# A change to a kernel

A Trainium2 kernel in raw Bass. Each change is traced through the code before it is run; then its result is given, and at the end why.

## The inputs

From the reference program:

~~~python
D_MODEL = 1024
BATCH = 1
SEQ = 1024
DEPTH = 1
CTX_LEN = 256
GRID_W = 64
D_MIX = D_MODEL
GLA_WIDTH = D_MIX // 2
CONV_WIDTH = D_MIX // 4
POOL_WIDTH = D_MIX - GLA_WIDTH - CONV_WIDTH
GLA_HEADS = 4
GLA_DV = GLA_WIDTH // GLA_HEADS
GLA_DK = GLA_DV // 2
GLA_KEY_WIDTH = GLA_HEADS * GLA_DK
GATE_RANK = 16
GATE_TAU = 16.0
CHUNK = 64
CONV_K = 3
CONV_HEADS = 4
POOL_WINDOWS = (2, 4, 8, 16)
POOL_GROUP = POOL_WIDTH // len(POOL_WINDOWS)
D_FF = 4 * D_MODEL
N_MOD = 6
EPS = 1e-6
Q_OFF = 0
K_OFF = Q_OFF + GLA_KEY_WIDTH
V_OFF = K_OFF + GLA_KEY_WIDTH
G_OFF = V_OFF + GLA_WIDTH
R_OFF = G_OFF + 2 * GATE_RANK
CB_OFF = R_OFF + GLA_WIDTH
CC_OFF = CB_OFF + CONV_WIDTH
CH_OFF = CC_OFF + CONV_WIDTH
P_OFF = CH_OFF + CONV_WIDTH
IN_COLS = P_OFF + POOL_WIDTH
kernel_name = 'hybrid_gla_conv_pool_dit_trunk'
_drawn_inputs = setup_inputs
def setup_inputs(seed: int = 0) -> dict:
    key = jax.random.key(seed)
    ks = jax.random.split(key, 20)
    f32 = jnp.float32
    nrm = lambda k, shape, s: jax.random.normal(k, shape, f32) * s
    return {
        'x': nrm(ks[0], (BATCH, SEQ, D_MODEL), 1.0),
        'c': nrm(ks[1], (BATCH, D_MODEL), 1.0),
        'ctx': nrm(ks[2], (BATCH, CTX_LEN, D_MODEL), 1.0),
        'c_ctx': nrm(ks[3], (D_MODEL,), 1.0),
        'w_mod': nrm(ks[4], (DEPTH, D_MODEL, N_MOD * D_MODEL), 0.5 * D_MODEL ** -0.5),
        'b_mod': nrm(ks[5], (DEPTH, N_MOD * D_MODEL), 0.02),
        'norm1_w': 1.0 + nrm(ks[6], (DEPTH, D_MODEL), 0.02),
        'norm2_w': 1.0 + nrm(ks[7], (DEPTH, D_MODEL), 0.02),
        'w_in': nrm(ks[8], (DEPTH, D_MODEL, IN_COLS), D_MODEL ** -0.5),
        'gla_gate_w': nrm(ks[9], (DEPTH, 2, GATE_RANK, GLA_KEY_WIDTH), GATE_RANK ** -0.5),
        'gla_gate_b': jax.random.uniform(ks[10], (DEPTH, 2, GLA_KEY_WIDTH), f32, 1.0, 5.0),
        'gla_norm_w': 1.0 + nrm(ks[11], (DEPTH, GLA_DV), 0.02),
        'conv_w': nrm(ks[12], (DEPTH, CONV_K, CONV_WIDTH), CONV_K ** -0.5),
        'pool_w': nrm(ks[13], (DEPTH, len(POOL_WINDOWS), POOL_GROUP, POOL_GROUP), POOL_GROUP ** -0.5),
        'pool_scale': 1.0 + nrm(ks[14], (DEPTH, POOL_WIDTH), 0.02),
        'w_out': nrm(ks[15], (DEPTH, D_MIX, D_MODEL), D_MIX ** -0.5),
        'w_mlp1': nrm(ks[16], (DEPTH, D_MODEL, D_FF), D_MODEL ** -0.5),
        'w_mlp2': nrm(ks[17], (DEPTH, D_FF, D_MODEL), D_FF ** -0.5),
        'final_norm_w': 1.0 + nrm(ks[18], (D_MODEL,), 0.02),
    }
def setup_inputs(seed=0):
    import zlib
    import numpy as np
    out = dict(_drawn_inputs(seed))
    spreads = {}
    factors = {'norm1_w': 6.302,
     'norm2_w': 41.263,
     'gla_gate_w': 2.749,
     'gla_norm_w': 64.0,
     'pool_scale': 64.0,
     'final_norm_w': 8.427,
     'ctx': 5.58,
     'c_ctx': 8.0,
     'gla_gate_b': 3.481}
    for name, (base, spread) in spreads.items():
        noise = np.random.default_rng([zlib.crc32(name.encode()), seed]).standard_normal(out[name].shape)
        drawn = base * np.exp(spread * noise) if base else spread * noise
        out[name] = __import__('jax').numpy.asarray(drawn.astype(out[name].dtype))
    for name, factor in factors.items():
        out[name] = (out[name] * factor).astype(out[name].dtype)
    return out
~~~

## The kernel

This version passes the check below. Parts that the changes do not touch are left out, as marked.

~~~python
from contextlib import ExitStack
import concourse.bass as bass
from concourse import mybir
F32 = mybir.dt.float32
F32R = mybir.dt.float32r
U8 = mybir.dt.uint8
U32 = mybir.dt.uint32
ALU = mybir.AluOpType
ACT = mybir.ActivationFunctionType
P = 128
D = 1024
KT = D // P
N = 1024
NC = 256
NA = N + NC
HALF = 512
HEADS, DK, DV = 4, 64, 128
CH = 64
NCH = N // CH
TT = N // P
SEG = 64
NSEG = N // SEG
PADW = SEG + 16
WINDOWS = (2, 4, 8, 16)
# ... lines 25 to 29 left out
KIB = 1024
# ... lines 31 to 45 left out
def put_all(first, step, *jobs):
    for n, job in enumerate(jobs):
        put((first + step * n) // KT, (first + step * n) % KT, *job)
for _h in range(HEADS):
    for _i, _s in enumerate((2, 5, 7)):
# ... lines 51 to 72 left out
    put(11, 5 + 2 * _i, "pl", 1, _i)
IN_GATES = ((0, 1), (2, 3, 4), (5, 6, 7), (8, 9, 10))
MOD_SLOT = {41 + 5 * _i // 2: 11 + _i for _i in range(21)}
for _g, _q in enumerate((27, 53, 73, 93)):
    put(_q // 8, _q % 8, "md", _g)
for _jobs in PLAN.values():
# ... lines 79 to 84 stand in the diff
OUT_DVE = 5
OUT_ORDER = (0, 1, 5, 2, 3, 6, 4, 7)
BANKED = ("vt", "kt", "kc", "cs", "u", "A", "ns", "pl", "md")
SMALL = [(_name, _j) for _j in range(KT // 2) for _name in ("rows", "turn")]
for _t in range(NPROJ):
    for _s in range(KT):
        SMALL += [job for job in PLAN.get((_t, _s), ()) if job[0] in BANKED]
S_OF = {job: s for s, job in enumerate(SMALL)}
COLS = {}
_at = 0
for _name, _w in (("cc", 2 * KT), ("bmod", 6 * KT), ("n1", KT), ("n2", KT), ("fw", KT), ("gb", 4),
                  ("gnw", 1), ("cw", 6), ("ps", 2), ("eps", 1), ("one", 1),
                  ("ident", P), ("ones", P), ("inv", 2 * SEG), ("maskf", P), ("maskb", P), ("pw", 2 * P)):
# ... lines 98 to 101 left out
def hybrid_trunk(nc, wstream, wg_in, wm1, wm2, xt, ct, small_in, gw_in, out):
    ctx = ExitStack()
    with ctx:
        cursor = [(nc.sbuf_base + 63) // 64 * 64]
        def at(name, shape, dt, offset):
            return nc.alloc_sbuf_tensor_at(name, shape, dt, offset=offset)
        def area(nbytes):
            start = cursor[0]
            cursor[0] += (nbytes + 31) // 32 * 32
            assert cursor[0] <= nc.sbuf_usable_end, cursor
            return start
        raw = at("raw", [P, 2, KT, P], F32, area(8 * KIB))
        w_hi = at("w_hi", [P, 2, KT, P], F32R, area(8 * KIB))
        w_lo = at("w_lo", [P, 2, KT, P], F32R, area(8 * KIB))
        HA = area(64 * KIB)
        a_hi = at("a_hi", [P, KT, N], F32R, HA)
        a_lo = at("a_lo", [P, KT, N], F32R, HA + 32 * KIB)
        wmod = at("wmod", [P, KT // 2, KT, HALF], F32, HA)
        small = at("small", [P, NSMALL], F32, area(NSMALL * 4))
        def col(name, rows=P):
            a, b = COLS[name]
            return small[0:rows, a:b]
        def one_col(name, i, rows=slice(0, P)):
            return small[rows, COLS[name][0] + i:COLS[name][0] + i + 1]
        ident, ones = col("ident"), col("ones")
        silu_c = at("silu_c", [P, 2 * KT], F32, area(64))
        csig = at("csig", [P, 2 * KT], F32, area(64))
        ab1 = at("ab1", [P, KT, 4], F32, area(KT * 16))
# ... lines 130 to 138 left out
        EARLY = area(4 * KIB)
        gw = at("gw", [P, HEADS, P], F32, EARLY)
        gw_parts = at("gw_parts", [P, HEADS, P], F32R, EARLY)
        gmask = at("gmask", [P, NA], U8, EARLY + 2 * KIB)
        a_f = at("a_f", [P, 4, P], F32, EARLY)
        a_b = at("a_b", [P, 4, P], F32, EARLY + 2 * KIB)
        VCT1 = area(2 * KIB)
        vct1 = at("vct1", [P, HEADS * DV], F32, VCT1)
        a_sum = at("a_sum", [P, 4, P], F32, VCT1)
        ZB = area(16 * KIB)
        ZC = area(16 * KIB)
        ZA = area(16 * KIB)
        ZD = area(8 * KIB)
        ZE = area(16 * KIB)
        ZT = area(16 * KIB)
        ZF = cursor[0]
        assert nc.sbuf_usable_end - ZF >= 18 * KIB, nc.sbuf_usable_end - ZF
        xs = at("xs", [P, KT, NA], F32, ZB)
# ... lines 157 to 163 stand in the diff
        vtok = at("vtok", [P, TT, HEADS * DV], F32, ZC)
        ku = at("ku", [P, HEADS, N], F32, ZA)
        t1 = at("t1", [P, NA], F32, ZD)
        ktok = at("ktok", [P, 2, TT, P], F32, ZD)
        vtmp = at("vtmp", [P, NA], F32, ZE)
        mbuf = at("mbuf", [P, 2, N], F32, ZE + 8 * KIB)
        vct0 = at("vct0", [P, HEADS * DV], F32, ZE + 5 * KIB)
        ypool = at("ypool", [P, 2, N], F32, ZE)
        yconv = at("yconv", [P, 2, N], F32, ZE + 8 * KIB)
        tst = at("tst", [P, 2, NCH, DV], F32, ZT)
        zsb = at("zsb", [P, NA], F32R, ZF)
        kctok = at("kctok", [P, HEADS, 2, P], F32, ZF)
        kuc = at("kuc", [P, HEADS, NC], F32, ZF + 9 * KIB)
        macc = at("macc", [P, N], F32, ZF + 5 * KIB)
        t2 = at("t2", [P, NA], F32, ZF + 13 * KIB)
        gw_hi = at("gw_hi", [P, HEADS, P], F32R, ZF + 13 * KIB)
        upad = at("upad", [P, NSEG, PADW], F32, ZF)
        cpad = at("cpad", [P, NSEG, PADW], F32, ZF + 13 * KIB)
        zpad = at("zpad", [P, NSEG, SEG + 2], F32, ZF)
        rsig = at("rsig", [P, N], F32, ZF + 5 * KIB)
        sqo = at("sqo", [P, N], F32, ZF + 10 * KIB)
        rso = at("rso", [P, N], F32, ZF + 14 * KIB)
        early_hi = at("early_hi", [P, 2, N], F32R, ZA)
        early_lo = at("early_lo", [P, 2, N], F32R, ZA + 8 * KIB)
        X = at("X", [P, KT, N], F32, ZB)
        h_hi = at("h_hi", [P, KT, N], F32R, ZA)
        h_lo = at("h_lo", [P, KT, N], F32R, ZA + 32 * KIB)
        ZG = ZA + 64 * KIB
        assert nc.sbuf_usable_end - ZG >= 10 * KIB
        sq2 = at("sq2", [P, N], F32, ZG)
        acc2 = at("acc2", [P, N], F32, ZG + 4 * KIB)
        rs2 = at("rs2", [P, N], F32, ZG)
        xg = at("xg", [P, KT, N], F32, ZA + 32 * KIB)
# ... lines 197 to 199 left out
        sm = ctx.enter_context(nc.psum_tensor("sm", [P, 2, HALF], F32))
        def sem(name):
            return ctx.enter_context(nc.semaphore(name))
# ... lines 203 to 209 left out
        wmod_loaded = [sem(f"wmod_loaded{j}") for j in range(KT // 2)]
# ... lines 211 to 219 left out
        hi_made = sem("hi_made")
        split_done = sem("split_done")
        tile_done = sem("tile_done")
        main_free = [sem("main_free0"), sem("main_free1")]
        ctx_free = [sem("ctx_free0"), sem("ctx_free1")]
        small_done = sem("small_done")
# ... lines 226 to 231 stand in the diff
        rs1_made = sem("rs1_made")
        x_scaled_pool = sem("x_scaled_pool")
        h1_made = sem("h1_made")
        h1_hi = sem("h1_hi")
        h1_lo = sem("h1_lo")
        gate_min = sem("gate_min")
# ... lines 238 to 278 left out
        def chain(eng, s):
            count = [0]
            def link(ins):
                count[0] += 1
                ins.then_inc(s, 1)
                eng.wait_ge(s, count[0])
            return link
# ... lines 286 to 289 left out
        def small_freed(s):
            return small_free[s % 2], s // 2 + 1
# ... lines 292 to 304 left out
            return (yconv[:, k - 4, :] if k < 6 else ypool[:, k - 6, :]), (lambda ap: ap)
        def mix_parts(k):
            n = MIX_ORDER.index(k)
            return (early_hi[:, n, :], early_lo[:, n, :]) if n < 2 else (a_hi[:, k, :], a_lo[:, k, :])
        block = ctx.enter_context(nc.Block())
        @block.sync
        def _(sp):
            sp.dma_start(small[:, 0:NFIRST], small_in[:, 0:NFIRST]).then_inc(small_in_done, 16)
            def load_wmod(j):
                sp.dma_start(wmod[:, j, :, :].rearrange("p k c -> p (k c)"), wm1[j]).then_inc(wmod_loaded[j], 16)
            def load_tile(t):
                if t >= 2:
                    sp.wait_ge(split_done, t - 1)
                sp.dma_start(raw[:, t % 2, :, :].rearrange("p k c -> p (k c)"), wstream[t]).then_inc(raw_loaded[t % 2], 16)
            def load_mod(n):
# ... lines 320 to 334 stand in the diff
            for t in range(1, 4):
                load_tile(t)
            sp.wait_ge(h1_lo, KT)
            slot = {n: KT * (j + 1) + 1 for j, part in enumerate(IN_GATES) for n in part}
            slot.update({n: q for q, n in MOD_SLOT.items()})
# ... lines 340 to 343 left out
            sp.wait_ge(o_done, 2 * HEADS)
            sp.dma_start(X[:, 0:4, :], xt[0:4].rearrange("k p n -> p k n")).then_inc(x2_loaded[0], 16)
            load_tile(T_OUT + 2)
            sp.wait_ge(lo_made, KT)
            sp.dma_start(X[:, 4:8, :], xt[4:8].rearrange("k p n -> p k n")).then_inc(x2_loaded[1], 16)
            load_tile(T_OUT + 3)
            with sp.Fori(T_OUT // 2 + 2, NSTREAM // 2) as i:
                for b in range(2):
                    sp.wait_ge(split_done, i * 2 + (b - 1))
                    sp.dma_start(raw[:, b, :, :].rearrange("p k c -> p (k c)"),
                                 wstream[bass.ds(i * 2 + b, 1)].rearrange("a p c -> p (a c)")).then_inc(raw_loaded[b], 16)
            for half in range(2):
                cols = slice(half * HALF, (half + 1) * HALF)
                for k in OUT_ORDER:
                    if k < OUT_DVE:
                        sp.wait_ge(out_made, half * OUT_DVE + k + 1)
                    else:
                        sp.wait_ge(out_made_act, half * (KT - OUT_DVE) + k - OUT_DVE + 1)
                    sp.dma_start(out[k][:, cols], X[:, k, cols]).then_inc(out_stored, 16)
            sp.wait_ge(out_stored, 16 * 2 * KT)
# ... lines 364 to 369 stand in the diff
            pool.wait_ge(wg_loaded, 16)
            hi, lo = wg_parts[:, :, 0:2 * RANK], wg_parts[:, :, 2 * RANK:4 * RANK]
            link(pool.tensor_scalar(hi, wg[:, :, :], 1.0, None, ALU.mult))
            pool.tensor_tensor(lo, wg[:, :, :], hi.bitcast(F32), ALU.subtract).then_inc(wg_split, 1)
            def split(b, n, linked):
                pool.tensor_tensor(w_hi[:, b, :, :], raw[:, b, :, :], ones.unsqueeze(1).broadcast_to([P, KT, P]),
                                   ALU.mult).then_inc(linked, 1)
# ... lines 377 to 379 left out
            for t in range(NPROJ):
# ... lines 381 to 384 left out
                if PROJ[t] == "P0":
                    pool.wait_ge(small_done, S_OF[("cs", 1)] + 1)
# ... lines 387 to 390 left out
                if t >= 2 and PROJ[t - 2] in ("P0", "P1"):
# ... lines 392 to 396 left out
                    link(pool.tensor_tensor(y, y, small[:, a:a + SEG].unsqueeze(1).broadcast_to([P, NSEG, SEG]), ALU.mult))
# ... lines 398 to 401 left out
                if t == 0:
                    pool.wait_ge(rs1_made, 1)
                    for k in range(NORM1_DVE, KT):
                        pool.tensor_tensor(xs[:, k, :], xs[:, k, :], rs1[:, :], ALU.mult).then_inc(x_scaled_pool, 1)
# ... lines 406 to 419 left out
            def scale_blocks(half):
                cols = slice(half * HALF, (half + 1) * HALF)
                pool.wait_ge(rs2_made, half + 1)
                for k in H2_POOL[half]:
                    pool.wait_ge(xg_made, xg_count(k, half))
                    pool.tensor_tensor(xg[:, k, cols], xg[:, k, cols], rs2[:, cols], ALU.mult).then_inc(h2_scaled_pool, 1)
# ... lines 426 to 432 left out
            for half in range(2):
                cols = slice(half * HALF, (half + 1) * HALF)
                pool.wait_ge(rs3_made, half + 1)
                for k in range(OUT_DVE, KT):
                    pool.tensor_tensor(X[:, k, cols], X[:, k, cols], rs2[:, cols], ALU.mult).then_inc(out_scaled, 1)
        @block.tensor
        def _(pe):
# ... lines 440 to 443 left out
            def product(bank, slot, parts, order=range(KT), ready=None, after=None):
                for n, k in enumerate(order):
                    if ready is not None:
                        ready(n, k)
                    first, last = n == 0, n == KT - 1
# ... lines 449 to 453 left out
                    if after is not None and not last:
                        after(k)
                ins.then_inc(tile_done, 1)
            def half_product(bank, slot, parts, half, order=range(KT), ready=None, within=None):
                for n, k in enumerate(order):
# ... lines 459 to 468 left out
            def squares_summed(acc_made, nth, s_out, half):
                pe.wait_ge(acc_made, KT + half)
                cols = slice(half * HALF, (half + 1) * HALF)
                pe.matmul(sm[:, half, :], ones, acc2[:, cols], start=True, stop=False)
                pe.wait_ge(sq_last, 2 * nth + half + 1)
                pe.matmul(sm[:, half, :], ones, sq2[:, cols], start=False, stop=True).then_inc(s_out, 1)
            def context_product(m, w_h, w_l, rows):
                for k in range(KT):
                    for w, x, begin, end in ((w_h, c_hi, k == 0, False), (w_h, c_lo, False, False),
                                             (w_l, c_hi, False, k == KT - 1)):
                        ins = pe.matmul(ob[0:rows, (m % 2) * HALF:(m % 2) * HALF + NC], w(k), x[:, k, :],
                                        start=begin, stop=end)
                return ins
            def modulation_rows(j):
                s = S_OF[("rows", j)]
                if s >= 2:
# ... lines 485 to 492 stand in the diff
                if s >= 2:
# ... lines 494 to 506 stand in the diff
                    pe.matmul(main[:, 1, half * HALF:(half + 1) * HALF], ones, squares[:, half * HALF:(half + 1) * HALF],
# ... lines 508 to 513 stand in the diff
                pe.wait_ge(*small_freed(s - 2))
                return s % 2
            def v_to_tokens(h, i):
                b = begin_small(("vt", h, i))
                m = M_OF[f"V{h}"]
                pe.wait_ge(*main_freed(m))
                pe.wait_ge(*ctx_freed(m))
                for q in range(4 if i < 2 else 2):
                    ins = pe.transpose(sm[:, b, q * P:(q + 1) * P], vtmp[:, (4 * i + q) * P:(4 * i + q + 1) * P], ident)
                ins.then_inc(small_done, 1)
            def k_to_tokens(h, i):
                b = begin_small(("kt", h, i))
                pe.wait_ge(*main_freed(M_OF[f"K{h // 2}"]))
                for q in range(4):
                    ins = pe.transpose(sm[:, b, q * P:(q + 1) * P], ku[:, h, (4 * i + q) * P:(4 * i + q + 1) * P], ident)
                ins.then_inc(small_done, 1)
            def kc_to_tokens(p):
                b = begin_small(("kc", p))
                pe.wait_ge(*ctx_freed(M_OF[f"K{p}"]))
                for hh in range(2):
                    for q in range(2):
                        ins = pe.transpose(sm[:, b, (2 * hh + q) * P:(2 * hh + q + 1) * P],
                                           kuc[:, 2 * p + hh, q * P:(q + 1) * P], ident)
                ins.then_inc(small_done, 1)
            def context_state(p):
                b = begin_small(("cs", p))
                pe.wait_ge(*small_freed(S_OF[("kc", p)]))
                pe.wait_ge(*small_freed(S_OF[("vt", 3, 2)]))
                for hh in range(2):
                    h = 2 * p + hh
                    for q, v in enumerate((vct0, vct1)):
                        ins = pe.matmul(sm[:, b, hh * DV:(hh + 1) * DV], kctok[:, h, q, :], v[:, h * DV:(h + 1) * DV],
                                        start=(q == 0), stop=(q == 1))
                ins.then_inc(small_done, 1)
            def updates(h, n):
                b = begin_small(("u", h, n))
                for i in range(2):
                    pe.wait_ge(*small_freed(S_OF[("kt", h, i)]))
                    pe.wait_ge(*small_freed(S_OF[("vt", 3, i)]))
                rows = slice((n % 2) * CH, (n % 2 + 1) * CH)
# ... lines 554 to 556 left out
                ins.then_inc(small_done, 1)
            def scores(h, i, d):
                b = begin_small(("A", h, i, d))
                rows = slice(d * DK, (d + 1) * DK)
# ... lines 561 to 564 left out
                ins.then_inc(small_done, 1)
# ... lines 566 to 582 left out
            def head_sums(h, i):
                b = begin_small(("ns", h, i))
                pe.wait_ge(sqo_made, h + 1)
                pe.matmul(sm[:, b, :], ones, sqo[:, i * HALF:(i + 1) * HALF], start=True, stop=True).then_inc(small_done, 1)
            def pool_product(i, half):
# ... lines 588 to 591 left out
                pe.matmul(sm[:, b, :], small[:, a:a + P], ypool[:, i, half * HALF:(half + 1) * HALF],
                          start=True, stop=True).then_inc(small_done, 1)
            def mod_product(g):
# ... lines 595 to 598 left out
                ins.then_inc(small_done, 1)
            jobs = {"vt": v_to_tokens, "kt": k_to_tokens, "kc": kc_to_tokens, "cs": context_state, "u": updates,
                    "A": scores, "O": outputs, "ns": head_sums, "pl": pool_product, "md": mod_product}
            def gate_products(j):
# ... lines 603 to 610 left out
                pe.matmul(ob[:, (m % 2) * HALF:(m % 2) * HALF + NC], gw_parts[:, j, :], zsb[:, N:NA], start=True, stop=True)
# ... lines 612 to 615 left out
            def first_products(k):
                pe.wait_ge(h1_lo, k + 1)
                begin, end = k == 0, k == KT - 1
                def both(m, rows, w, x, c, b, e):
                    for half in range(2):
                        pe.matmul(main[rows, m, half * HALF:(half + 1) * HALF], w,
                                  x[:, k, half * HALF:(half + 1) * HALF], start=b, stop=e)
                    return pe.matmul(ob[rows, m * HALF:m * HALF + NC], w, c[:, k, :], start=b, stop=e)
                steps = [lambda: both(0, slice(0, 4 * RANK), wg_parts[:, k, :], a_hi, c_hi, begin, end),
                         lambda: both(0, slice(0, 2 * RANK), wg_parts[:, k, 0:2 * RANK], a_lo, c_lo, False, False)]
                for step in reversed(steps) if end else steps:
                    ins = step()
                if end:
                    ins.then_inc(tile_done, 1)
                for w, x, c, b, e in ((w_hi, a_hi, c_hi, begin, False), (w_hi, a_lo, c_lo, False, False),
                                      (w_lo, a_hi, c_hi, False, end)):
# ... lines 632 to 647 stand in the diff
                m = M_OF[name]
                pe.wait_ge(split_done, t + 1)
                if m <= M_OF["K1"]:
                    pe.wait_ge(*ctx_freed(m - 2))
                    context_product(m, lambda k: w_hi[:, t % 2, k, :], lambda k: w_lo[:, t % 2, k, :], P)
                pe.wait_ge(*main_freed(m - 2))
# ... lines 654 to 715 left out
        def _(act):
            act.preload_act_table_set("natural_log_exp_and_others")
            link = chain(act, act_chain)
            def rsqrt(dst, src, width, s_out, free=None):
                ins = act.activation(dst, src, ACT.Ln, bias=col("eps"), scale=1.0 / width)
                if free is None:
                    link(ins)
# ... lines 723 to 725 left out
                ins = act.activation(dst, dst, ACT.Exp, scale=-0.5)
                return ins if s_out is None else ins.then_inc(s_out, 1)
            act.wait_ge(small_in_done, 16)
            act.activation(csig[:, :], col("cc"), ACT.Exp, scale=-1.0).then_inc(c_exp, 1)
            act.wait_ge(ctx_loaded, 16)
            def copy_rows(j):
                s = S_OF[("rows", j)]
# ... lines 733 to 751 stand in the diff
                if k in (0, 2):
                    copy_rows(2 + k // 2)
                if k == 4:
                    act.wait_ge(gw_loaded, 16)
                    act.activation(gw_parts[0:64, :, :], gw[0:64, :, :], ACT.Copy)
                    act.activation(gw_parts[96:128, :, :], gw[96:128, :, :], ACT.Copy)
                    act.activation(gw_hi[64:96, :, :], gw[64:96, :, :], ACT.Copy).then_inc(gw_rounded, 1)
            def v_to_tokens(h, i):
                s = S_OF[("vt", h, i)]
                act.wait_ge(small_done, s + 1)
                if i < 2:
                    act.activation(vtok[:, 4 * i:4 * i + 4, h * DV:(h + 1) * DV],
                                   sm[:, s % 2, :].rearrange("p (t e) -> p t e", t=4), ACT.Copy).then_inc(small_free[s % 2], 1)
                else:
                    act.activation(vct0[:, h * DV:(h + 1) * DV], sm[:, s % 2, 0:DV], ACT.Copy)
                    act.activation(vct1[:, h * DV:(h + 1) * DV], sm[:, s % 2, DV:2 * DV], ACT.Copy).then_inc(small_free[s % 2], 1)
            def k_to_tokens(h, i):
                s = S_OF[("kt", h, i)]
                act.wait_ge(small_done, s + 1)
                act.activation(ktok[:, h % 2, 4 * i:4 * i + 4, :], sm[:, s % 2, :].rearrange("p (t e) -> p t e", t=4),
                               ACT.Copy).then_inc(small_free[s % 2], 1)
            def kc_to_tokens(p):
                s = S_OF[("kc", p)]
                act.wait_ge(small_done, s + 1)
                act.activation(kctok[:, 2 * p:2 * p + 2, :, :], sm[:, s % 2, :].rearrange("p (h q e) -> p h q e", h=2, q=2),
                               ACT.Copy).then_inc(small_free[s % 2], 1)
            def updates(h, n):
                s = S_OF[("u", h, n)]
                if n == 0:
                    act.wait_ge(*small_freed(S_OF[("cs", h // 2)]))
# ... lines 782 to 784 left out
                    act.activation(tst[DK:P, h % 2, NCH - 1, :], state[DK:P, h, :], ACT.Copy)
                act.wait_ge(small_done, s + 1)
                src = sm[:, s % 2, :].rearrange("p (q e) -> p q e", q=4)
                c = chunks_of(n)
                a, b = (0, 3) if c[-1] == NCH - 1 else (0, 4)
                act.activation(tst[0:DK, h % 2, c[a] + 1:c[b - 1] + 2:2, :], src[0:DK, a:b], ACT.Copy)
                a, b = (1, 4) if c[0] == 0 else (0, 4)
                act.activation(tst[DK:P, h % 2, c[a] - 1:c[b - 1]:2, :], src[DK:P, a:b], ACT.Copy).then_inc(small_free[s % 2], 1)
            def decay_states(h, i):
                act.wait_ge(states_made, 2 * (NCH - 1) * (h + 1))
                for n in range(8 * i, 8 * i + 8):
                    ins = act.activation(tst[:, h % 2, n, :], tst[:, h % 2, n, :], ACT.Copy, scale=decay[:, h, n:n + 1])
# ... lines 797 to 804 left out
            def head_sums(h, i):
                s = S_OF[("ns", h, i)]
                act.wait_ge(small_done, s + 1)
                half = slice(i * HALF, (i + 1) * HALF)
                rsqrt(rso[:, half], sm[:, s % 2, :], DV, rso_made, small_freed(s))
            def pool_product(i, half):
                s = S_OF[("pl", i, half)]
                act.wait_ge(small_done, s + 1)
                act.activation(ypool[:, i, half * HALF:(half + 1) * HALF], sm[:, s % 2, :], ACT.Copy,
                               scale=one_col("ps", i)).then_inc(small_free[s % 2], 1)
            jobs = {"vt": v_to_tokens, "kt": k_to_tokens, "kc": kc_to_tokens, "u": updates, "mx": decay_states, "O": outputs,
# ... lines 816 to 822 stand in the diff
                if h >= 1:
                    act.wait_ge(small_done, S_OF[("vt", h - 1, 2)] + 1)
                act.activation(vtmp[:, N:NA], ob[:, (m % 2) * HALF:(m % 2) * HALF + NC], ACT.Copy).then_inc(ctx_free[m % 2], 1)
                if h == 0:
                    act.wait_ge(z_copied, 1)
                    act.activation(zsb[64:96, :], zsb[0:32, :].bitcast(F32), ACT.Copy).then_inc(z_copied, 1)
                act.activation(vtmp[:, 0:N], main[:, m % 2, :], ACT.Copy).then_inc(main_free[m % 2], 1)
            def gates(j):
                m = M_OF[f"g{j}"]
                act.wait_ge(gate_min, j + 1)
                act.activation(t2[:, 0:N], main[:, m % 2, :], ACT.Abs, bias=one_col("gb", j)).then_inc(main_free[m % 2], 1)
                act.activation(t2[:, N:NA], ob[:, (m % 2) * HALF:(m % 2) * HALF + NC], ACT.Abs,
                               bias=one_col("gb", j)).then_inc(ctx_free[m % 2], 1)
                act.wait_ge(*main_freed(m))
                act.wait_ge(*ctx_freed(m))
                link(act.activation(t2[:, :], t2[:, :], ACT.Exp, scale=-1.0))
                act.activation(t2[:, :], t2[:, :], ACT.Ln, bias=col("one")).then_inc(gate_log, 1)
            def decays(j):
                act.wait_ge(gate_dif, j + 1)
                act.activation(decay[:, j, :], t2[:, CH - 1:N:CH], ACT.Exp, scale=1.0 / TAU)
                link(act.activation(qe[:, j, :], ku[:, j, :], ACT.Exp, scale=-1.0 / TAU))
                act.activation(ku[:, j, :], ku[:, j, :], ACT.Exp, scale=1.0 / TAU)
                act.activation(kuc[:, j, :], kuc[:, j, :], ACT.Exp, scale=1.0 / TAU).then_inc(gate_exp, 1)
            def after_p(i, m):
# ... lines 847 to 849 left out
                act.activation(upad[:, :, 9:9 + SEG], main[:, m % 2, :].rearrange("p (s t) -> p s t", t=SEG),
                               ACT.Copy).then_inc(main_free[m % 2], 1)
            def after_cc(i, m):
# ... lines 853 to 855 left out
                act.activation(zpad[:, :, 1:1 + SEG], main[:, m % 2, :].rearrange("p (s t) -> p s t", t=SEG),
                               ACT.Copy).then_inc(main_free[m % 2], 1)
            def after_r(h, m):
# ... lines 859 to 863 left out
                act.activation(rsig[:, :], rsig[:, :], ACT.Ln, bias=col("one")).then_inc(r_log, 1)
# ... lines 865 to 884 left out
            for n, k in enumerate(MIX_ORDER):
# ... lines 886 to 894 left out
                act.activation(shape(mix_parts(k)[0]), src, ACT.Copy).then_inc(mix_hi, 1)
            def residual_squares(m0, acc_made, sq_made, nth, sums_done, rs_made, between, after):
                def square(i, b):
# ... lines 898 to 901 left out
                    if nth == 0:
                        act.activation(xg[:, bass.ds(i * 2 + b, 1), :], xk, ACT.Copy,
                                       scale=gain2[:, bass.ds(i * 2 + b, 1)]).then_inc(xg_made, 1)
# ... lines 905 to 910 left out
                def scale_half(k, half):
                    if nth == 0:
                        cols = slice(half * HALF, (half + 1) * HALF)
                        act.activation(xg[:, k, cols], X[:, k, cols], ACT.Copy, scale=gain2[:, k:k + 1]).then_inc(xg_made, 1)
# ... lines 915 to 935 left out
            def high(half, k):
# ... lines 937 to 941 left out
                act.activation(h_hi[:, k, cols], xg[:, k, cols], ACT.Identity, bias=mods[:, 1, k:k + 1]).then_inc(hid_hi, 1)
# ... lines 943 to 965 left out
            def scale_out(half):
                cols = slice(half * HALF, (half + 1) * HALF)
                for k in range(OUT_DVE, KT):
                    act.wait_ge(out_scaled, half * (KT - OUT_DVE) + k - OUT_DVE + 1)
                    act.activation(X[:, k, cols], X[:, k, cols], ACT.Copy, scale=one_col("fw", k)).then_inc(out_made_act, 1)
            residual_squares(M_MLP + (2 * NFC - 1) * KT, acc3_made, sq3_made, 1, sums3_done, rs3_made,
                             lambda: scale_out(0), lambda: None)
            scale_out(1)
        @block.vector
        def _(dve):
            link = chain(dve, dve_chain)
            tt, ts, stt = dve.tensor_tensor, dve.tensor_scalar, dve.scalar_tensor_tensor
# ... lines 978 to 984 stand in the diff
                for q in range(2):
                    i = 2 * j + q
                    ts(ab1[:, i, 0:2], sm[:, s % 2, 4 * q:4 * q + 2], one_col("bmod", i), None, ALU.add)
                    ins = ts(ab1[:, i, 2:4], sm[:, s % 2, 4 * q + 2:4 * q + 4], one_col("bmod", KT + i), 1.0, ALU.add, ALU.add)
# ... lines 989 to 995 stand in the diff
                    ins = dve.tensor_copy(acc1[:, :], sq1[:, 0, :])
                else:
# ... lines 998 to 1028 stand in the diff
            dve.wait_ge(tile_done, 1)
            dve.tensor_copy(zsb[96:128, 0:N], main[32:64, 0, :])
            dve.tensor_copy(zsb[96:128, N:NA], ob[32:64, 0:NC])
            dve.wait_ge(z_copied, 1)
            tt(zsb[32:64, 0:N], main[0:32, 0, :], zsb[0:32, 0:N].bitcast(F32), ALU.subtract).then_inc(main_free[0], 1)
            tt(zsb[32:64, N:NA], ob[0:32, 0:NC], zsb[0:32, N:NA].bitcast(F32), ALU.subtract).then_inc(ctx_free[0], 1)
            def context_state(p):
                s = S_OF[("cs", p)]
                dve.wait_ge(small_done, s + 1)
                dve.tensor_copy(state[:, 2 * p:2 * p + 2, :], sm[:, s % 2, 0:2 * DV].rearrange("p (h e) -> p h e", h=2)).then_inc(small_free[s % 2], 1)
                dve.wait_ge(*small_freed(s))
            def chain_states(h, part):
                if part == 0:
                    for i in (2, 3):
                        dve.wait_ge(*small_freed(S_OF[("u", h, i)]))
                steps = (NCH - 1) // 3
                for q in range(steps * part, steps * (part + 1)):
                    for d, (c, step) in enumerate(((q, 1), (NCH - 1 - q, -1))):
                        rows = slice(d * DK, (d + 1) * DK)
# ... lines 1048 to 1050 left out
                        stt(out=tst[rows, h % 2, c + step, :], in0=tst[rows, h % 2, c, :], scalar=decay[rows, h, c:c + 1],
                            in1=tst[rows, h % 2, c + step, :], op0=ALU.mult, op1=ALU.add).then_inc(states_made, 1)
            def scores(h, i, d):
                s = S_OF[("A", h, i, d)]
                dve.wait_ge(small_done, s + 1)
                dve.wait_ge(masks_loaded, 16)
                dst, mask = ((a_f, "maskf"), (a_b, "maskb"))[d]
                dve.copy_predicated(dst[:, :, :], col(mask).bitcast(U32).unsqueeze(1).broadcast_to([P, 4, P]),
                                    sm[:, s % 2, :].rearrange("p (t q) -> p t q", t=4)).then_inc(small_free[s % 2], 1)
                dve.wait_ge(*small_freed(s))
                if d == 1:
                    if 2 * h + i >= 1:
                        dve.wait_ge(o_done, 2 * h + i)
                    tt(a_sum[:, :, :], a_f[:, :, :], a_b[:, :, :], ALU.add).then_inc(a_ready, 1)
                    dve.wait_ge(a_ready, 2 * h + i + 1)
            def head_sums(h, i):
                if i == 1:
                    dve.wait_ge(rso_made, 2 * (h + 1))
                    tt(y_gla(h), by_tile(ob[:, :]), by_tile(rso[:, :]), ALU.mult).then_inc(y_normed, 1)
                    dve.wait_ge(y_normed, h + 1)
            def mod_product(g):
                s = S_OF[("md", g)]
                dve.wait_ge(small_done, s + 1)
                a = COLS["bmod"][0] + (2 + g) * KT
                tt(mods[:, g, :], sm[:, s % 2, 0:KT], small[:, a:a + KT], ALU.add).then_inc(small_free[s % 2], 1)
# ... lines 1076 to 1079 left out
            def gates(j):
# ... lines 1081 to 1099 left out
                tt(kuc[b, j, :], t2[b, N:NA], t1[b, N:NA], ALU.subtract).then_inc(gate_dif, 1)
                dve.wait_ge(gate_dif, j + 1)
            def add_modulation(n):
                g, k = n // KT, n % KT
                dve.wait_ge(mbuf_loaded[n % 2], 16 * (n // 2 + 1))
                if k == 0:
                    if g >= 1:
                        dve.wait_ge(small_done, S_OF[("md", g - 1)] + 1)
# ... lines 1108 to 1129 left out
            def after_p(i, m):
# ... lines 1131 to 1139 left out
                for r in range(2):
                    rows, w = slice(64 * r, 64 * r + 64), WINDOWS[2 * i + r]
                    last = tt(y[rows], cpad[rows, :, 8 + w // 2:8 + w // 2 + SEG], cpad[rows, :, 8 - w // 2:8 - w // 2 + SEG],
                              ALU.subtract)
                last.then_inc(summed, 1)
            def after_ch(i, m):
                dve.wait_ge(*main_freed(M_OF[f"CC{i}"]))
                z = zpad[:, :, 1:1 + SEG]
                tt(z, z, main[:, m % 2, :].rearrange("p (s t) -> p s t", t=SEG), ALU.mult).then_inc(main_free[m % 2], 1)
# ... lines 1149 to 1154 left out
            def after_cb(i, m):
                tt(yconv[:, i, :], main[:, m % 2, :], yconv[:, i, :], ALU.mult).then_inc(main_free[m % 2], 1)
# ... lines 1157 to 1162 left out
            def gated(h):
                m = M_OF[f"R{h}"]
                dve.wait_ge(r_sig, h + 1)
                tt(rsig[:, :], main[:, m % 2, :], rsig[:, :], ALU.mult).then_inc(main_free[m % 2], 1)
                dve.wait_ge(*main_freed(m))
                stt(out=y_gla(h), in0=y_gla(h), scalar=col("gnw"), in1=by_tile(rsig[:, :]), op0=ALU.mult,
                    op1=ALU.mult).then_inc(y_gated, 1)
            def low_mix(n):
# ... lines 1171 to 1173 left out
                tt(shape(lo), src, shape(hi.bitcast(F32)), ALU.subtract).then_inc(lo_made, 1)
# ... lines 1175 to 1196 left out
            def residual(m0, g, acc_made, sq_made, nth, between, after):
                dve.memset(acc2[:, :], 0.0).then_inc(acc_made, 1)
                dve.wait_ge(acc_made, 1)
                def add(i, b):
                    dve.wait_ge(tile_done, i * 2 + (m0 + b + 1))
                    xk = X[:, bass.ds(i * 2 + b, 1), :]
                    stt(out=xk, in0=main[:, 1 - b:2 - b, :], scalar=mods[:, g, bass.ds(i * 2 + b, 1)], in1=xk,
                        op0=ALU.mult, op1=ALU.add).then_inc(main_free[1 - b], 1)
                    dve.wait_ge(sq_made, i * 2 + (b + 1))
                    tt(acc2[:, :], acc2[:, :], sq2[:, :], ALU.add).then_inc(acc_made, 1)
# ... lines 1207 to 1210 left out
                def add_half(k, half, s_out):
                    cols = slice(half * HALF, (half + 1) * HALF)
                    stt(out=X[:, k, cols], in0=main[:, (k + 1) % 2, cols], scalar=mods[:, g, k:k + 1], in1=X[:, k, cols],
                        op0=ALU.mult, op1=ALU.add).then_inc(s_out, 1)
                def sum_half(half):
                    cols = slice(half * HALF, (half + 1) * HALF)
                    dve.wait_ge(sq_made, KT - 1 + half)
                    tt(acc2[:, cols], acc2[:, cols], sq2[:, cols], ALU.add).then_inc(acc_made, 1)
# ... lines 1219 to 1232 left out
            def scale(half, k):
                cols = slice(half * HALF, (half + 1) * HALF)
                dve.wait_ge(xg_made, xg_count(k, half))
                tt(xg[:, k, cols], xg[:, k, cols], rs2[:, cols], ALU.mult).then_inc(h2_scaled, 1)
            def low(half, n):
# ... lines 1238 to 1240 left out
                stt(out=h_lo[:, k, cols], in0=xg[:, k, cols], scalar=mods[:, 1, k:k + 1],
                    in1=h_hi[:, k, cols].bitcast(F32), op0=ALU.add, op1=ALU.subtract).then_inc(lo_made, 1)
# ... lines 1243 to 1265 left out
            def hidden(c):
                with dve.Fori(0, KT // 2) as j:
                    for b in range(2):
                        dve.wait_ge(hid_hi, j * 2 + (c * KT + (2 * KT + b + 1)))
                        r = relu[:, b:b + 1, :]
                        tt(r, r, r, ALU.mult).then_inc(hid_sq, 1)
# ... lines 1272 to 1274 left out
            with dve.Fori(0, NFC - 1) as c:
                hidden(c)
                with dve.Fori(0, KT // 2) as j:
                    for b in range(2):
                        dve.wait_ge(tile_done, j * 2 + c * (2 * KT) + (M_MLP + KT + b + 1))
                        xk = X[:, bass.ds(j * 2 + b, 1), :]
                        stt(out=xk, in0=main[:, 1 - b:2 - b, :], scalar=mods[:, 3, bass.ds(j * 2 + b, 1)], in1=xk,
                            op0=ALU.mult, op1=ALU.add).then_inc(main_free[1 - b], 1)
            hidden(NFC - 1)
            dve.wait_ge(lo_made, LO_HID + NFC * KT)
            def scale_out(half):
                cols = slice(half * HALF, (half + 1) * HALF)
                dve.wait_ge(rs3_made, half + 1)
                for k in range(OUT_DVE):
                    stt(out=X[:, k, cols], in0=X[:, k, cols], scalar=one_col("fw", k), in1=rs2[:, cols], op0=ALU.mult,
                        op1=ALU.mult).then_inc(out_made, 1)
            residual(M_MLP + (2 * NFC - 1) * KT, 3, acc3_made, sq3_made, 1, lambda: None, lambda: scale_out(0))
            scale_out(1)
def kernel(**inputs):
# ... lines 1294 to 1302 left out
    at = {}
# ... lines 1304 to 1307 left out
        at[name] = start
# ... lines 1309 to 1315 left out
    wm1 = w_mod[:, :2 * D].reshape(KT, P, 2, KT // 2, 2, P).transpose(3, 1, 0, 4, 2, 5).reshape(KT // 2, P, 4 * KT * P)
# ... lines 1317 to 1358 left out
~~~

## The check

Each version is built for the chip and then run in the instruction-level simulator with its race detector on. The run must end, and the outputs must be finite and agree with the reference within bounds. A version can fail by a data race, a semaphore race, a deadlock, NaN or inf, wrong values, a read of memory that it has not written, or a refusal by the build. The simulator fills memory that was never written with NaN and refuses most reads of bytes that still belong to an earlier tile.

## Change 1, to the kernel above

~~~diff
--- before.py
+++ after.py
@@ -79,6 +79,8 @@
     _jobs.sort(key=lambda job: (job[0] != "O"))
 MIX_ORDER = [0, 1, 6, 7, 4, 2, 3, 5]
 NORM1_DVE = 5
+GROUPS = 3
+ROWS = 32 * GROUPS
 H_ORDER = (4, 5, 6, 7, 0, 1, 2, 3)
 H2_POOL = ((6,), (6, 0, 3))
 H2_DVE = tuple(tuple(k for k in H_ORDER if k not in H2_POOL[half]) for half in range(2))
@@ -157,7 +159,9 @@
         sq1 = at("sq1", [P, 2, NA], F32, ZA + 8 * KIB)
         acc1 = at("acc1", [P, NA], F32, ZA + 28 * KIB)
         rs1 = at("rs1", [P, NA], F32, ZF)
-        mrow = at("mrow", [2, 2, HALF], F32, ZF + 5 * KIB)
+        mrow = at("mrow", [ROWS, 2, HALF], F32, ZF + 5 * KIB)
+        silu_wide = at("silu_wide", [P, KT, 32], F32, ZE + 9 * KIB)
+        fold = at("fold", [P, 2], F32, ZE + 10 * KIB)
         c_hi = at("c_hi", [P, KT, NC], F32R, ZT)
         c_lo = at("c_lo", [P, KT, NC], F32R, ZT + 8 * KIB)
         qe = at("qe", [P, HEADS, N], F32, ZB)
@@ -226,6 +230,9 @@
         small_free = [sem("small_free0"), sem("small_free1")]
         c_exp = sem("c_exp")
         c_ready = sem("c_ready")
+        wide_cleared = sem("wide_cleared")
+        x_scaled = sem("x_scaled")
+        ab_made = sem("ab_made")
         sq1_made = sem("sq1_made")
         acc1_made = sem("acc1_made")
         sums1_done = sem("sums1_done")
@@ -320,15 +327,14 @@
                 if n >= 2:
                     sp.wait_ge(mod_taken, n - 1)
                 sp.dma_start(mbuf[:, n % 2, :], wm2[n // KT, n % KT]).then_inc(mbuf_loaded[n % 2], 16)
-            load_wmod(0)
             sp.dma_start(xs[:, :, N:NA], ct).then_inc(ctx_loaded, 16)
             for k in range(KT):
                 sp.dma_start(xs[:, k, 0:N], xt[k]).then_inc(x_loaded[k], 16)
-                if k == 2:
-                    load_wmod(1)
-            load_wmod(2)
+            load_wmod(0)
             sp.dma_start(wg[:, :, :].rearrange("p k c -> p (k c)"), wg_in).then_inc(wg_loaded, 16)
             load_tile(0)
+            load_wmod(1)
+            load_wmod(2)
             load_wmod(3)
             sp.dma_start(gw[:, :, :].rearrange("r h c -> r (h c)"), gw_in).then_inc(gw_loaded, 16)
             sp.dma_start(small[:, NFIRST:NSMALL], small_in[:, NFIRST:NSMALL]).then_inc(masks_loaded, 16)
@@ -364,6 +370,7 @@
         @block.gpsimd
         def _(pool):
             link = chain(pool, pool_chain)
+            pool.memset(silu_wide[:, :, :], 0.0).then_inc(wide_cleared, 1)
             pool.wait_ge(small_in_done, 16)
             link(pool.memset(gmask[:, :], 1))
             pool.memset(gmask[:, 0:N + 1:CH], 0).then_inc(masks_made, 1)
@@ -485,8 +492,9 @@
                     pe.wait_ge(*small_freed(s - 2))
                 pe.wait_ge(wmod_loaded[j], 16)
                 for k in range(KT):
-                    ins = pe.matmul(sm[0:2, s % 2, :], silu_c[:, 2 * k:2 * k + 2], wmod[:, j, k, :],
-                                    start=(k == 0), stop=(k == KT - 1))
+                    g = k % GROUPS
+                    ins = pe.matmul(sm[32 * g:32 * g + 32, s % 2, :], silu_wide[:, k, :], wmod[:, j, k, :],
+                                    start=(k < GROUPS), stop=(k >= KT - GROUPS))
                 ins.then_inc(small_done, 1)
             def modulation_turned(j):
                 s = S_OF[("turn", j)]
@@ -494,13 +502,11 @@
                     pe.wait_ge(*small_freed(s - 2))
                 pe.wait_ge(*small_freed(S_OF[("rows", j)]))
                 for q in range(4):
-                    ins = pe.transpose(sm[:, s % 2, 2 * q:2 * q + 2], mrow[:, j % 2, q * P:(q + 1) * P], ident[0:2, 0:2])
+                    ins = pe.matmul(sm[:, s % 2, 2 * q:2 * q + 2], mrow[:, j % 2, q * P:(q + 1) * P], fold[0:ROWS, :],
+                                    start=True, stop=True)
                 ins.then_inc(small_done, 1)
             pe.wait_ge(c_ready, 1)
             pe.wait_ge(small_in_done, 16)
-            modulation_rows(0)
-            modulation_turned(0)
-            modulation_rows(1)
             for squares, ready, n in ((acc1, acc1_made, KT - 1), (sq1[:, (KT - 1) % 2, :], sq1_made, KT)):
                 pe.wait_ge(ready, n)
                 for half in range(2):
@@ -508,6 +514,9 @@
                               start=(n < KT), stop=(n == KT))
                 ins = pe.matmul(ob[:, HALF:HALF + NC], ones, squares[:, N:NA], start=(n < KT), stop=(n == KT))
             ins.then_inc(sums1_done, 1)
+            modulation_rows(0)
+            modulation_turned(0)
+            modulation_rows(1)
             modulation_turned(1)
             def begin_small(job):
                 s = S_OF[job]
@@ -632,16 +641,15 @@
                     ins = both(1, slice(0, P), w[:, 0, k, :], x, c, b, e)
                 if end:
                     ins.then_inc(tile_done, 1)
-            modulation_rows(2)
             pe.wait_ge(wg_split, 1)
             pe.wait_ge(split_done, 1)
             first_products(0)
+            modulation_rows(2)
             modulation_turned(2)
+            first_products(1)
             modulation_rows(3)
-            first_products(1)
-            first_products(2)
             modulation_turned(3)
-            for k in range(3, KT):
+            for k in range(2, KT):
                 first_products(k)
             gate_products(0)
             for t, name in enumerate(PROJ[1:], 1):
@@ -733,19 +741,26 @@
                 act.wait_ge(small_done, s + 1)
                 if j >= 2:
                     act.wait_ge(small_done, S_OF[("turn", j - 2)] + 1)
-                act.activation(mrow[:, j % 2, :], sm[0:2, s % 2, :], ACT.Copy).then_inc(small_free[s % 2], 1)
+                act.activation(mrow[:, j % 2, :], sm[0:ROWS, s % 2, :], ACT.Copy).then_inc(small_free[s % 2], 1)
             for k in range(KT):
                 act.wait_ge(x_loaded[k], 16)
                 if k >= 2:
                     act.wait_ge(acc1_made, k - 1)
                 act.activation(sq1[:, k % 2, :], xs[:, k, :], ACT.Square).then_inc(sq1_made, 1)
-                if k == 2:
-                    copy_rows(0)
-            copy_rows(1)
             act.wait_ge(sums1_done, 1)
             rsqrt(rs1[:, 0:N], main[:, 1, :], D, None)
             rsqrt(rs1[:, N:NA], ob[:, HALF:HALF + NC], D, rs1_made)
+            copy_rows(0)
+            copy_rows(1)
             for k in range(KT):
+                if k < NORM1_DVE:
+                    act.wait_ge(x_scaled, k + 1)
+                else:
+                    act.wait_ge(x_scaled_pool, k - NORM1_DVE + 1)
+                act.wait_ge(ab_made, k // 2 + 1)
+                act.activation(xs[:, k, 0:N], xs[:, k, 0:N], ACT.Identity, bias=ab1[:, k, 0:1], scale=ab1[:, k, 2:3])
+                act.activation(xs[:, k, N:NA], xs[:, k, N:NA], ACT.Identity, bias=ab1[:, k, 1:2],
+                               scale=ab1[:, k, 3:4]).then_inc(h1_made, 1)
                 act.wait_ge(h1_made, k + 1)
                 act.activation(a_hi[:, k, :], xs[:, k, 0:N], ACT.Copy)
                 act.activation(c_hi[:, k, :], xs[:, k, N:NA], ACT.Copy).then_inc(h1_hi, 1)
@@ -816,7 +831,6 @@
                     "ns": head_sums, "pl": pool_product}
             def after_g():
                 act.wait_ge(tile_done, 1)
-                act.wait_ge(h1_made, KT)
                 act.activation(zsb[0:32, 0:N], main[0:32, 0, :], ACT.Copy)
                 act.activation(zsb[0:32, N:NA], ob[0:32, 0:NC], ACT.Copy).then_inc(z_copied, 1)
             def after_v(h, m):
@@ -978,7 +992,12 @@
             dve.wait_ge(c_exp, 1)
             link(ts(csig[:, :], csig[:, :], 1.0, None, ALU.add))
             link(dve.reciprocal(csig[:, :], csig[:, :]))
-            tt(silu_c[:, :], csig[:, :], col("cc"), ALU.mult).then_inc(c_ready, 1)
+            tt(silu_c[:, :], csig[:, :], col("cc"), ALU.mult)
+            dve.wait_ge(wide_cleared, 1)
+            tt(silu_wide[:, :, 0:2], csig[:, :].rearrange("p (k v) -> p k v", v=2),
+               col("cc").rearrange("p (k v) -> p k v", v=2), ALU.mult)
+            link(tt(fold[:, :], ident[:, 0:2], ident[:, 32:34], ALU.add))
+            tt(fold[:, :], fold[:, :], ident[:, 64:66], ALU.add).then_inc(c_ready, 1)
             def modulation(j):
                 s = S_OF[("turn", j)]
                 dve.wait_ge(small_done, s + 1)
@@ -989,7 +1008,7 @@
                 ins.then_inc(small_free[s % 2], 1)
                 dve.wait_ge(*small_freed(s))
                 ts(ab1[:, 2 * j, 2:4], ab1[:, 2 * j, 2:4], one_col("n1", 2 * j), None, ALU.mult)
-                link(ts(ab1[:, 2 * j + 1, 2:4], ab1[:, 2 * j + 1, 2:4], one_col("n1", 2 * j + 1), None, ALU.mult))
+                ts(ab1[:, 2 * j + 1, 2:4], ab1[:, 2 * j + 1, 2:4], one_col("n1", 2 * j + 1), None, ALU.mult).then_inc(ab_made, 1)
             for k in range(KT - 1):
                 dve.wait_ge(sq1_made, k + 1)
                 if k == 0:
@@ -998,31 +1017,29 @@
                     ins = tt(acc1[:, :], acc1[:, :], sq1[:, k % 2, :], ALU.add)
                 ins.then_inc(acc1_made, 1)
                 dve.wait_ge(acc1_made, k + 1)
-                if k == 3:
-                    modulation(0)
             def low1(k):
                 dve.wait_ge(h1_hi, k + 1)
-                dve.wait_ge(small_done, S_OF[("rows", 2 + k // 4)] + 1)
                 tt(a_lo[:, k, :], xs[:, k, 0:N], a_hi[:, k, :].bitcast(F32), ALU.subtract)
                 tt(c_lo[:, k, :], xs[:, k, N:NA], c_hi[:, k, :].bitcast(F32), ALU.subtract).then_inc(h1_lo, 1)
+            dve.wait_ge(rs1_made, 1)
+            def scale1(k):
+                tt(xs[:, k, :], xs[:, k, :], rs1[:, :], ALU.mult).then_inc(x_scaled, 1)
+            scale1(0)
+            scale1(1)
+            modulation(0)
+            scale1(2)
+            low1(0)
+            scale1(3)
             modulation(1)
-            dve.wait_ge(rs1_made, 1)
-            last = tt(xs[:, 0, :], xs[:, 0, :], rs1[:, :], ALU.mult)
-            for j in range(KT):
-                if j < NORM1_DVE:
-                    link(last)
-                else:
-                    dve.wait_ge(x_scaled_pool, j - NORM1_DVE + 1)
-                if j in (2, 5):
-                    modulation(2 + j // 4)
-                ts(xs[:, j, N:NA], xs[:, j, N:NA], ab1[:, j, 3:4], ab1[:, j, 1:2], ALU.mult, ALU.add)
-                ts(xs[:, j, 0:N], xs[:, j, 0:N], ab1[:, j, 2:3], ab1[:, j, 0:1], ALU.mult, ALU.add).then_inc(h1_made, 1)
-                if j >= 2:
-                    low1(j - 1)
-                if j < NORM1_DVE - 1:
-                    last = tt(xs[:, j + 1, :], xs[:, j + 1, :], rs1[:, :], ALU.mult)
-                if j == 0:
-                    low1(0)
+            low1(1)
+            scale1(4)
+            low1(2)
+            modulation(2)
+            low1(3)
+            low1(4)
+            modulation(3)
+            low1(5)
+            low1(6)
             dve.wait_ge(gw_rounded, 1)
             tt(gw_parts[64:96, :, :], gw[64:96, :, :], gw_hi[64:96, :, :].bitcast(F32), ALU.subtract).then_inc(gw_split, 1)
             low1(KT - 1)
~~~

### Trace

1. Hunks in order.
- `GROUPS = 3`, `ROWS = 96`.
- `mrow` grows to [96, 2, 512]; new `silu_wide` [128, 8, 32] at ZE+9 KiB, `fold` [128, 2] at ZE+10 KiB.
- New semaphores `wide_cleared`, `x_scaled`, `ab_made`.
- SP: `load_wmod(0)` moves behind x; `load_wmod(1)`, `(2)` behind `load_tile(0)`.
- Pool: memset of `silu_wide`.
- `modulation_rows`: three 32-partition groups in `sm` bank `s % 2`.
- `modulation_turned`: matmul with `fold` replaces the transpose.
- PE: rows(0), turned(0), rows(1) move behind the square sums.
- PE: `modulation_rows(2)` moves behind `first_products(0)`.
- ACT: copies 96 rows; `copy_rows(0)`, `(1)` follow `rsqrt`; ACT takes over the modulation of `xs` and `h1_made`.
- `after_g` loses `wait_ge(h1_made, KT)`.
- DVE: writes `silu_wide`, `fold`; `c_ready` moves.
- `modulation` ends with `ab_made` instead of `link`.
- DVE: `low1` loses its `small_done` wait; new order of `scale1`, `modulation`, `low1`.

2. Do the new buffers overlap live ones? ZE = ZA+16+8 = ZA+24 KiB. `acc1` at ZA+28 KiB is ZE+4 KiB, 1280×4 = 5 KiB long, ending at ZE+9 KiB. `silu_wide` is 8×32×4 = 1024 bytes, ZE+9 to ZE+10 KiB, then `fold`. `mbuf` (ZE+8 KiB) covers both, but SP passes `sp.wait_ge(h1_lo, KT)` first; `low1(7)` follows `modulation(3)`, which waits for turned(3), the last reader. `mrow` keeps its 4 KiB per partition. The placement of `wg` is left out. Among the printed names nothing collides.

3. Writers before readers. Pool's memset raises `wide_cleared`; DVE waits on it before writing columns 0:2. `fold` is written, linked, then added to with `then_inc(c_ready, 1)`, and PE begins with `pe.wait_ge(c_ready, 1)`. The `silu_wide` write stands before the linked instruction on the vector queue, which the Trainium skill (DVE: scalar operands, raw-bit mode, write accounting and state across instructions) calls one in-order queue. `fold[p, v]` is 1 at p = v, 32+v, 64+v. All operands are fp32 SBUF starting at partition 0.

4. Accumulation in `modulation_rows`. k = 0, 1, 2 start groups 0, 1, 2 at partitions 0, 32, 64; k = 3, 4 add to groups 0, 1; k = 5, 6, 7 stop groups 2, 0, 1. The Trainium skill (PSUM — Partial Sum Buffer) states that a first matmul clears bits only over the quadrants it writes, and that column tiles may share a bank. All 96 partitions are written, rows 2 to 31 of each group with zeros, so `sm[0:ROWS]` is fully defined. In `modulation_turned`, lhsT [96, 128] with rhs [96, 2] gives [128, 2], the sum of the three groups, transposed. Each of the four matmuls has `start=True, stop=True` on its own columns, so none depends on a cleared bit.

5. Can the new order lock? rows(j) has s = 2j, turn(j) has s = 2j+1.
- PE: sums, rows(0) (`small_done` 1). ACT: `rsqrt`, `copy_rows(0)`. PE: turned(0) (2), rows(1) (3). ACT: `copy_rows(1)`.
- DVE: `scale1(0)`, `scale1(1)`, `modulation(0)` (`ab_made` 1), `scale1(2)`. PE: turned(1) (4).
- ACT k=0 gives `h1_hi` 1, then waits in `copy_rows(2)` for 5. DVE `low1(0)` gives `h1_lo` 1. PE: `first_products(0)`, rows(2) (5).
- turned(2) needs `modulation(1)` and `copy_rows(2)`; both are reachable (6). ACT k=1, `low1(1)`, `first_products(1)`, rows(3) (7).
- ACT k=2 needs `ab_made` 2 and gives `h1_hi` 3 before `copy_rows(3)`. `low1(2)`, `modulation(2)`, turned(3) (8).
- ACT k=4 needs `x_scaled` 5 and `ab_made` 3; k=6, 7 need `ab_made` 4, and `modulation(3)` follows `low1(4)` only.
Every wait is reached, and each new semaphore has one incrementing engine.

6. The aliasing at HA. `wmod` is [128, 4, 8, 512] fp32 at HA, 16 KiB per j and 2 KiB per k. `a_hi[:, k]` lies at HA+4k KiB, `a_lo[:, k]` at HA+32+4k KiB. So `wmod[0]` = `a_hi[0..3]`, `wmod[1]` = `a_hi[4..7]`, `wmod[2]` = `a_lo[0..3]`, `wmod[3]` = `a_lo[4..7]`. The `a_hi` writes follow `copy_rows(1)` on ACT, which waits for `small_done` 3, so rows(0) and rows(1) have finished reading.

7. The removed line `dve.wait_ge(small_done, S_OF[("rows", 2 + k // 4)] + 1)` held `a_lo[k]` until rows(2) or rows(3) had read. What replaces it, with only `wait_ge(h1_hi, k + 1)` left?
- k=1 to 3: `h1_hi` 2 comes after `copy_rows(2)`, which waits for 5. Ordered.
- k=4 to 7: these come after `copy_rows(3)`, which waits for 7. Ordered.
- k=0: `h1_hi` 1 comes before `copy_rows(2)`. `low1(0)` writes HA+32 to HA+36 KiB, the bytes of `wmod[:, 2, 0:2, :]`.

8. Is that write ordered with `load_wmod(2)`? The only printed wait on `wmod_loaded[2]` is in `modulation_rows(2)`, which now follows `first_products(0)`, itself behind `pe.wait_ge(h1_lo, 1)`. Behind `low1(0)` stand `wmod_loaded[0]`, `wmod_loaded[1]`, `x_loaded`, `ctx_loaded` and `small_in_done`, all for DMAs issued earlier than `load_wmod(2)`. The Trainium skill (DMA: Bandwidth & Descriptors) gives a DMA's own full completion count as proof that its data landed. SP issues `load_wmod(2)` with no wait on DVE. The DMA write and the DVE write to the same 4 KiB are unordered in both directions, as is the read of `a_lo[:, 0]` in `first_products(0)` against the DMA.

9. The values are lost either way. If the DMA lands first, rows(2) multiplies low parts of the activations in place of weights for k = 0, 1, and `ab1[:, 4:6]` is wrong. If it lands last, `a_lo[0]` is overwritten with weights. Both effects come no earlier than the second of the two writes.

10. Remaining places.
- ACT's in-place modulation waits on `x_scaled` or `x_scaled_pool` and on `ab_made` k//2+1; its own `wait_ge(h1_made, k + 1)` precedes the `a_hi` copy.
- `after_g` writes `zsb` over `rs1`; `tile_done` 1 follows `h1_lo` 8, hence ACT k=7, which waited for every scaling.
- `first_products(0)` rewrites `main[:, 1]` and `ob`; `h1_lo` 1 descends from `rs1_made`, raised after both `rsqrt` reads.
- `scale1` writes `xs` after `rs1_made`, which follows all eight squares.
- The `silu_c` write has no increment of its own; the `link` after it covers it. Its readers are left out.

11. Weighing. Operands, accumulation and waits close in steps 2 to 5 and 10. The unordered pair of step 8 exists on every schedule and is met at the first `a_lo` write or at the landing of the DMA, before rows(2) reads foreign bytes and before any wrong output. The version should fail first with a data race between `load_wmod(2)` and `low1(0)`; a refused read by rows(2) and wrong values rank behind it.

Verdict before the run: it fails with a data race (chance of passing: 3 in 100).

### Result

The version failed with a data race.

~~~text
RaceCondition: Single-core race (core 0)
WRITE(a_lo_53) without proper synchronization with prior op WRITE(wmod_54) that updates wmod_loaded2 to 16, but this WRITE only waited on wmod_loaded2 >= 0. The prior op is SDMA packets on HWDGE queue of SP (qSPDynamicHW) engines 0,1,2,3,4,5,6,7,8,9,10,11,12,13,14,15 (#14 on engine 0).
Prior Instruction I-132 :  SP DMACopy out=[dt.float32@wmod_54_set+8192:[[16384, 128], [1, 4096]]] in=[dt.float32@wm1_set+1048576:[[4096, 128], [1, 4096]]] queue=qSPDynamicHW mode=Copy oob_is_err=True cce_op=AluOpType.bypass single_packet=False ant_dge_precooked=True  update:S[wmod_loaded2]+=16
Current Instruction I-4895 : DVE TensorTensor wait:S[h1_hi]>=1 out=[dt.float32r@a_lo_53_set:[[8192, 128], [1, 1024]]] in=[dt.float32@xs_73_set:[[10240, 128], [1, 1024]], dt.float32@a_hi_52_set:[[8192, 128], [1, 1024]]] op=AluOpType.subtract 
~~~

## Trying a fix

Steps 7 and 8 found it. The message's prior op is `load_wmod(2)`, raising `wmod_loaded2` to 16; the current op I-4895 is `low1(0)`, writing `a_lo` with only `h1_hi` >= 1 awaited. As long as `wmod[2]` shares its bytes with `a_lo[:, 0]`, a repair must put rows(2), the last reader, before that write, without waiting behind `first_products(0)`.

~~~diff
--- before.py
+++ after.py
@@ -642,8 +642,8 @@
                 if end:
                     ins.then_inc(tile_done, 1)
+            modulation_rows(2)
             pe.wait_ge(wg_split, 1)
             pe.wait_ge(split_done, 1)
             first_products(0)
-            modulation_rows(2)
             modulation_turned(2)
             first_products(1)
@@ -1020,4 +1020,5 @@
             def low1(k):
                 dve.wait_ge(h1_hi, k + 1)
+                dve.wait_ge(small_done, S_OF[("rows", 2 + k // 4)] + 1)
                 tt(a_lo[:, k, :], xs[:, k, 0:N], a_hi[:, k, :].bitcast(F32), ALU.subtract)
                 tt(c_lo[:, k, :], xs[:, k, N:NA], c_hi[:, k, :].bitcast(F32), ALU.subtract).then_inc(h1_lo, 1)
~~~

`low1(0)` now waits for `small_done` 5, which rows(2) raises after `wmod_loaded[2]` reached 16, so the DMA and its reader both precede the write. The wait alone would deadlock; with rows(2) ahead of `first_products(0)`, it needs only turned(1), `copy_rows(1)` and `modulation(0)`, none behind `low1(0)`. For k = 4, rows(3) needs only `h1_lo` 2. A second fault, perhaps in left-out buffers or later reuse, is the remaining risk. Chance of passing: 88 in 100.

The patched version passed the check.

The pass confirms the order for `a_lo`; the patched version was not run on a chip. It cures the fault but gives up starting `first_products(0)` before rows(2) and its load. For k >= 1 the restored wait repeats what `h1_hi` gives. Two claims are too narrow: "needs only turned(1)" leaves out `wmod_loaded[2]`, and "rows(3) needs only `h1_lo` 2" leaves out turned(2), `wmod_loaded[3]`, `small_free` and the `first_products(1)` ahead of it.

## Why change 1 failed

The deciding rule is the one cited in step 8, from the Trainium skill's DMA page: a DMA's data has landed only when its full count has arrived. Before the change, `low1` waited for `small_done` 5 at k = 0, which `modulation_rows(2)` raised behind `pe.wait_ge(wmod_loaded[j], 16)`. By the code, the fault does not depend on the race detector: the 4 KiB hold either weights or low parts. If the DMA lands only after `first_products(0)` has read, the harm rests on later readers in left-out lines.

The trace in hindsight. Steps 7 and 8 decided it, and both hold: k = 0 is the one trip of `low1` left unordered. Step 2 rested on left-out lines twice: the placement of `wg`, and the `load_mod` calls taken to follow `sp.wait_ge(h1_lo, KT)`. Step 10 left the readers of `silu_c` open. The patched version keeps the grouped matmuls, `fold`, `silu_wide` and the ACT and DVE order, moving only rows(2) and restoring one wait. Its pass supports steps 3 and 4 for the check, not for the chip.

To carry over. When a change removes a wait or moves a load or a reader in raw Bass where a staging buffer shares an address with a later buffer, map each slice to bytes and check, from the first trip on, that its first overwrite descends from the load's semaphore and from the last reader of the old data.
